# A change to a kernel

A Trainium2 kernel in raw Bass. Each change is traced through the code before it is run; then its result is given, and at the end why.

## The inputs

From the reference program:

~~~python
D_MODEL = 1024
BATCH = 1
SEQ = 256
DEPTH = 2
N_A = DEPTH // 2
N_B = DEPTH - N_A
CONV_W = 3
N_HEADS = 8
HEAD_DIM = D_MODEL // N_HEADS
BLOCK = 256
TOPK = 3
Q_CHUNK = 32
ROT_DIM = HEAD_DIM // 4
ROPE_THETA = 500000.0
MEM_LEN = 256
MEM_HEADS = 4
MEM_HEAD_DIM = D_MODEL // MEM_HEADS
D_FF = ((8 * D_MODEL + 3 * 256 - 1) // (3 * 256)) * 256
EPS = 1e-6
DEPTH_2 = 1
DN_HEADS = 8
DN_HEAD_DIM = 128
DN_WIDTH = DN_HEADS * DN_HEAD_DIM
CONV_K = 5
CHUNK = 64
MLA_HEADS = 8
Q_LORA = 512
KV_LORA = 256
NOPE_DIM = 128
ROPE_DIM = 64
V_DIM = 128
QK_DIM = NOPE_DIM + ROPE_DIM
MLA_WIDTH = MLA_HEADS * V_DIM
ROPE_THETA_2 = 10000.0
Q_BLOCK = 128
N_EXPERTS = 16
CAPACITY_FACTOR = 2
D_EXPERT = 1024
N_BRANCHES = 2
N_MOD = 6
IN_SPLITS = (3 * DN_WIDTH,
             DN_WIDTH,
             2 * DN_HEADS,
             2 * DN_HEADS,
             Q_LORA,
             KV_LORA,
             ROPE_DIM,
             N_BRANCHES * D_MODEL)
N_IN = sum(IN_SPLITS)
def setup_inputs(seed=0):
    out = dict(first_inputs(seed))
    for name, value in second_inputs(seed + 1).items():
        if name != "x":
            out[name + "_2"] = value
    return out
def setup_inputs(seed=0):
    import zlib
    import numpy as np
    out = dict(_drawn_inputs(seed))
    spreads = {}
    factors = {'norm_mem': 8.0,
     'norm_memkv': 8.0,
     'norm_ffn': 3.278,
     'norm_final': 2.714,
     'kv_norm': 8.0,
     'b_mod_2': 4.165,
     'g_mix_2': 5.612,
     'a_log_2': 2.745,
     'dn_o_gain_2': 8.0,
     'q_gain_2': 8.0,
     'w_uq_2': 3.131,
     'kv_gain_2': 8.0,
     'g_ffn_2': 5.005}
    for name, (base, spread) in spreads.items():
        noise = np.random.default_rng([zlib.crc32(name.encode()), seed]).standard_normal(out[name].shape)
        drawn = base * np.exp(spread * noise) if base else spread * noise
        out[name] = __import__('jax').numpy.asarray(drawn.astype(out[name].dtype))
    for name, factor in factors.items():
        out[name] = (out[name] * factor).astype(out[name].dtype)
    return out
~~~

## The kernel

This version passes the check below. Parts that the changes do not touch are left out, as marked.

~~~python
import math
import concourse.bass as bass
import numpy as np
from concourse import mybir
ALU = mybir.AluOpType
ACT = mybir.ActivationFunctionType
F32 = mybir.dt.float32
F32R = mybir.dt.float32r
I32 = mybir.dt.int32
AX_X = mybir.AxisListType.X
P = 128
EPS = 1e-6
# ... lines 13 to 16 left out
BANK = 512
SEQ = 256
D = 1024
KT = D // P
TT = SEQ // P
D_FF = 2816
FT = D_FF // P
ROT = 32
# ... lines 25 to 29 left out
ROPE_2 = 64
# ... lines 31 to 33 left out
TWO_PI = 2.0 * math.pi
# ... lines 35 to 37 left out
ROUND = 1.5 * 2.0**23
class Queue:
    def __init__(self, sem, chain):
        self.sem, self.n, self.ops = sem, 0, []
        self.chain, self.links = chain, 0
    def do(self, fn, *after):
        self.n += 1
        def run(e):
            for sem, value in after:
                e.wait_ge(sem, value)
            fn(e).then_inc(self.sem, 1)
        self.ops.append(run)
        return (self.sem, self.n)
    def raw(self, fn):
        self.ops.append(fn)
class Chain:
    def __init__(self, e, sem, base):
        self.e, self.sem, self.base, self.k = e, sem, base, 0
    def link(self, ins):
        self.k += 1
        ins.then_inc(self.sem, 1)
        self.e.wait_ge(self.sem, self.base + self.k)
def build(nc, A, out, debug=None):
    sbuf_at = {}
    top = [0]
    def place(name, shape, dt, offset=None):
        size = 4 * int(np.prod(shape[1:]))
        if offset is None:
            offset = top[0]
            top[0] += (size + 31) // 32 * 32
        sbuf_at[name] = offset
        return nc.alloc_sbuf_tensor_at(name, list(shape), dt, offset=BASE + offset)
    BASE = (nc.sbuf_base + 63) // 64 * 64
    S = {n: nc.alloc_semaphore(n) for n in (
        "pe_done", "act_done", "dve_done", "pool_done", "sp_done",
        "pe_chain", "act_chain", "dve_chain", "pool_chain",
        "hi_ready", "lo_ready", "chunk_used", "act_evac", "dve_evac")}
# ... lines 75 to 82 left out
    bank = [nc.alloc_psum_tensor(f"bank{b}", [P, BANK], F32) for b in range(8)]
    G = bank[:4]
    X = bank[4:]
# ... lines 86 to 89 left out
    h_hi = place("h_hi", [P, KT, SEQ], F32R)
    h_lo = place("h_lo", [P, KT, SEQ], F32R)
    xn = place("xn", [P, TT, D], F32)
    ident = place("ident", [P, P], F32)
    ones = place("ones", [P, P], F32)
    vcol = place("vcol", [P, 256], F32)
    small = place("small", [P, 192], F32)
    neg_half = place("neg_half", [P, 8], F32)
    swap1 = place("swap1", [ROT, ROT], F32)
    swap2 = place("swap2", [ROPE_2, ROPE_2], F32)
    rope1 = place("rope1", [ROT, 2, SEQ], F32)
    rope2 = place("rope2", [ROPE_2, 2, SEQ], F32)
    a_hi = place("a_hi", [P, FT, SEQ], F32R)
    a_lo = place("a_lo", [P, FT, SEQ], F32R)
    invf = place("invf", [ROPE_2, 2], F32)
    F0 = top[0]
    class Stream:
# ... lines 107 to 113 stand in the diff
        return (S["chunk_used"], RING + st.n)
    def act_evacs():
        return (S["act_evac"], st.evac_a)
    def dve_evacs():
        return (S["dve_evac"], st.evac_v)
    def finish(result=None):
        stored = nc.alloc_semaphore("stored")
        waits = [all_used(), dve_evacs(), act_evacs(), (S["dve_done"], dve.n), (S["pool_done"], pool.n)]
        if debug is not None:
            load_chunks(AHEAD, cols(A["conv_w_in"][0]), st.n)
        def store(e):
            for w in waits:
                e.wait_ge(*w)
            e.dma_start(out[0].rearrange("(t p) d -> p t d", p=P), (x if result is None else result)[:, :, :]).then_inc(stored, 16)
# ... lines 128 to 149 left out
        (dst, src), = parts
        h = dst.shape[1] // 2
        return [(dst[:, 0:h, :], src[:, 0:h, :]), (dst[:, h:2 * h, :], src[:, h:2 * h, :])]
    def load_chunks(n, source, base):
        def run(e):
            def one(c, u):
# ... lines 156 to 158 left out
                for dst, src in halves(source(c, raw[slot])):
                    e.dma_start(dst, src).then_inc(raw_in[slot], 16)
# ... lines 161 to 163 left out
    def hi_split(e, m, slot):
        e.wait_ge(raw_in[slot], (m - slot) * (LANDED // RING) + LANDED)
        e.wait_ge(S["chunk_used"], m + 1)
        e.activation(whi[slot][:, :], raw[slot][:, :], ACT.Copy).then_inc(S["hi_ready"], 1)
    def lo_split(e, m, slot):
        e.wait_ge(S["hi_ready"], m + 1)
        e.wait_ge(S["chunk_used"], m + 1)
        e.tensor_tensor(wlo[slot][:, :], raw[slot][:, :], whi[slot][:, :].bitcast(F32),
                        ALU.subtract).then_inc(S["lo_ready"], 1)
    def first_splits():
        for m in range(AHEAD):
            act.raw(lambda e, m=m: hi_split(e, m, m % RING))
            dve.raw(lambda e, m=m: lo_split(e, m, m % RING))
    def gemm(n, source, pe_chunk, act_chunk=None, dve_chunk=None, ready=(), act_ready=(),
             dve_ready=(), last=False, act_links=0, dve_links=0, pe_free=None, evac_every=True):
# ... lines 179 to 191 stand in the diff
                    if dve_chunk is not None:
                        e.wait_ge(S["dve_evac"], ev + c - 3)
                    else:
                        e.wait_ge(S["act_evac"], ea + c - 3)
# ... lines 196 to 204 left out
        def runner(split, chunk, waits, sem, evbase, links, chain):
            def run(e):
                def one(c, u):
                    splits(e, c, u, split, 0)
                    if chunk is not None:
                        if isinstance(c, int) and c == 0:
                            for s_, v_ in waits:
                                e.wait_ge(s_, v_)
                        e.wait_ge(S["chunk_used"], RING + base + c + 1)
                        ch = Chain(e, chain[0], chain[1] + c * links)
                        chunk(e, c, u, ch).then_inc(sem, 1)
                        assert ch.k == links, (ch.k, links)
                if chunk is not None:
                    for s_, v_ in waits:
                        e.wait_ge(s_, v_)
# ... lines 220 to 225 left out
        act.links += act_links * n
        dve.links += dve_links * n
        if act_chunk is not None:
            st.evac_a += n
# ... lines 230 to 235 stand in the diff
        k = K // P
        def source(c, slot):
            return [(slot[:, 0:k * width].rearrange("p (k n) -> p k n", k=k),
                     v[:, :, bass.ds(c * width + first, width)])]
        return source
    def chain_sources(*pairs):
        def source(c, slot):
            for n_, s_ in pairs:
                if c < n_:
                    return s_(c, slot)
                c -= n_
        return source
    def fm_chunk(bh, bl, width=256, kts=KT):
        def chunk(e, c, u, slot):
# ... lines 250 to 255 stand in the diff
                    ins = e.matmul(dst, wlo[slot][:, lo:hi_], bh[:, k, :], start=False,
                                   stop=(k == kts - 1))
            return ins
        return chunk
    def tm_chunk(bh, bl, width=256, kts=KT):
        def chunk(e, c, u, slot):
# ... lines 262 to 267 stand in the diff
                    e.matmul(dst, bh[:, k, xs], w1, start=False, stop=False)
                    ins = e.matmul(dst, bl[:, k, xs], w0, start=False, stop=(k == kts - 1))
            return ins
        return chunk
# ... lines 272 to 274 left out
    def copy_tm(dst, width=256):
# ... lines 276 to 278 left out
    def add_tm(dst, width=256):
        def chunk(e, c, u, ch):
            d = dst[:, :, bass.ds(c * width, width)]
            return e.tensor_tensor(d, d, G[u][:, :].rearrange("p (t n) -> p t n", t=TT), ALU.add)
        return chunk
# ... lines 284 to 286 left out
    vat, r = {}, 0
    for n_, k_ in VROWS:
        vat[n_] = r
        r += k_
    V1 = r
    vrow = place("vrow", [P, 2, P], F32, offset=sbuf_at["xn"])
    n_misc = 0
    def col(name, k=0):
        return vcol[:, vat[name] + k:vat[name] + k + 1]
# ... lines 296 to 304 stand in the diff
    def load_vectors(e):
        for n_, k_ in VROWS:
            src = A[n_]
            flat = src.rearrange(" ".join("abc"[:len(src.shape)]) + " -> (" + " ".join("abc"[:len(src.shape)]) + ")")
            e.dma_start(vrow[vat[n_]:vat[n_] + k_, 0, :], flat.rearrange("(k p) -> k p", p=P)).then_inc(misc, 16)
        w5 = A["conv_w_2"][0].rearrange("w (k p) -> (w k) p", p=P)
        e.dma_start(vrow[0:CONV2 * 24, 1, :], w5).then_inc(misc, 16)
        e.dma_start(invf[:, :], A["inv_freq"]).then_inc(pos_in, 16)
        for j, nm in enumerate(("positions", "positions_2")):
            e.dma_start(pos_i[:, j, :], A[nm].broadcast_to((ROPE_2, SEQ))).then_inc(pos_in, 16)
# ... lines 315 to 321 left out
    t_id = pool.do(lambda e: e.affine_select(out=ident[:, :], in_=ident[:, :], compare_op=ALU.not_equal,
                                             fill=1.0, base=0, pattern=[[-1, P]], channel_multiplier=1), t)
    for sw, n_ in ((swap1, ROT), (swap2, ROPE_2)):
# ... lines 325 to 330 left out
    t_swap = t
    act.raw(lambda e: e.wait_ge(*t_nh))
    for n_ in range(4):
        act.raw(lambda e, n_=n_: e.activation(small[:, 160 + n_:161 + n_], neg_half[:, 0:1], ACT.Copy).then_inc(S["act_evac"], 1))
        act.raw(lambda e, n_=n_: e.activation(small[:, 164 + n_:165 + n_], neg_half[:, 0:1], ACT.Copy).then_inc(S["chunk_used"], 1))
        dve.raw(lambda e, n_=n_: e.memset(small[:, 168 + n_:169 + n_], 0.0).then_inc(S["dve_evac"], 1))
        dve.raw(lambda e, n_=n_: e.memset(small[:, 172 + n_:173 + n_], 0.0).then_inc(S["lo_ready"], 1))
    first_splits()
    pe.do(lambda e: e.transpose(X[0][:, 0:V1], vrow[0:V1, 0, :], ident[0:V1, 0:V1]), MISC, t_id)
    t = pe.do(lambda e: e.transpose(X[0][:, 128:128 + 120], vrow[0:120, 1, :], ident[0:120, 0:120]))
    dve.do(lambda e: e.tensor_copy(vcol[:, 0:V1], X[0][:, 0:V1]), t)
    t_vcol = dve.do(lambda e: e.tensor_copy(vcol[:, 128:248], X[0][:, 128:248]))
# ... lines 343 to 364 stand in the diff
        slot_of["n"] += 1
        ss, rs = small[:, s0:s0 + 2], small[:, s0 + 2:s0 + 4]
        a_ = dve.do(lambda e: e.tensor_tensor_reduce(
            out=xn[:, 0, 0:width], in0=src[:, 0, :], in1=src[:, 0, :], scale=1.0, scalar=0.0,
            op0=ALU.mult, op1=ALU.add, accum_out=ss[:, 0:1]), *ready)
        b_ = act.do(lambda e: e.activation(xn[:, 1, 0:width], src[:, 1, :], ACT.Square,
                                           accum_out=ss[:, 1:2]), *ready)
# ... lines 372 to 406 stand in the diff
        def scores(h):
            b = h % 2
            w = list(ready) + ([xfree[b]] if xfree[b] else []) + ([t_soft[h - 2]] if h >= 2 else [])
# ... lines 410 to 414 left out
        def softmax(h, ts):
# ... lines 416 to 421 left out
            if causal is not None:
                tm = dve.do(lambda e: e.tensor_tensor(p3[:, :, :], s3, causal[:, :, :], ALU.add), ts, *wfree, *ready)
                src = p3[:, :, :]
                soft_free = tm
            else:
                tm = ts
                src = s3
            t = dve.do(lambda e: e.tensor_reduce(mx, src, AX_X, ALU.max), tm)
            t = dve.do(lambda e: e.tensor_scalar(nb, mx, -scale, None, ALU.mult), t)
            for t_ in range(TT):
                te = act.do(lambda e, t_=t_: e.activation(
# ... lines 433 to 455 left out
        def values(h, tc):
# ... lines 457 to 466 left out
            th = act.do(lambda e: e.activation(a_hi[:, h * kts:(h + 1) * kts, :], o3, ACT.Copy), tok, *free)
            tl = dve.do(lambda e: e.tensor_tensor(a_lo[:, h * kts:(h + 1) * kts, :], o3,
                                                  a_hi[:, h * kts:(h + 1) * kts, :].bitcast(F32),
# ... lines 470 to 475 stand in the diff
        for h in range(heads):
            if h + 1 < heads:
                ts = scores(h + 1)
            tc = turn(h, tp)
# ... lines 480 to 485 stand in the diff
    qT = place("qT", [P, KT, SEQ], F32, offset=F0)
    kT = place("kT", [P, KT, SEQ], F32, offset=F0 + 8192)
    vv = place("vv", [P, TT, D], F32, offset=F0 + 16384)
    mem = place("mem", [P, TT, D], F32, offset=F0 + 24640)
# ... lines 490 to 492 left out
    ht_f = place("ht_f", [P, 2, 2, SEQ], F32, offset=F0 + 38976)
    bc_flat = place("bc_flat", [P, 2 * KT * SEQ], F32, offset=F0)
# ... lines 495 to 501 left out
    mem_in = nc.alloc_semaphore("mem_in")
    def load_mem(e):
        e.dma_start(mem[:, :, :], A["mem"][0].rearrange("(t p) d -> p t d", p=P)).then_inc(mem_in, 16)
    act.raw(load_mem)
    t = pool.do(lambda e: e.memset(causal[:, :, :], 0.0))
    for t_ in range(TT):
# ... lines 508 to 510 left out
    t_causal = t
    def flat(v):
        return v
    th = norm_to_features(x, [(x_in, 16)], lambda k: col("norm_mix", k), None, [])
# ... lines 515 to 522 stand in the diff
        ch.link(e.tensor_tensor(z2, G[u][:, :].rearrange("p (k t) -> p k t", k=2), cT[:, k0:k0 + 2, :], ALU.mult))
        for k in (k0, k0 + 1):
            y = cT[:, k, :]
            for w in range(CONV1):
# ... lines 527 to 529 left out
                else:
                    ch.link(e.scalar_tensor_tensor(out=y, in0=zT[:, k, w:w + SEQ], scalar=wc, in1=y,
                                                   op0=ALU.mult, op1=ALU.add))
        y2 = cT[:, k0:k0 + 2, :]
        ch.link(e.tensor_tensor(y2, y2, bT[:, k0:k0 + 2, :], ALU.mult))
# ... lines 535 to 544 stand in the diff
        gemm(4, cols(W, first=D), tm_chunk(h_hi, h_lo), act_chunk=copy_tm(vv))
        tx = norm_to_features(x, [x_ready], lambda k: col("norm_mem", 8 * l + k), None, [all_used()])
        gemm(4, cols(A["mem_w_q"][l]), fm_chunk(h_hi, h_lo), act_chunk=copy_fm(qT), ready=[tx])
        def score(e, h, t_, dst):
            for k in (2 * h, 2 * h + 1):
                ins = e.matmul(dst, qT[:, k, t_ * P:(t_ + 1) * P], kT[:, k, :], start=(k == 2 * h), stop=(k == 2 * h + 1))
            return ins
        to = attention(4, 2, 256 ** -0.5, score, vv, (pb0, pb1), ptb, [act_evacs(), dve_evacs()], free=[all_used()])
        gemm(4, cols(A["mem_w_o"][l]), tm_chunk(a_hi, a_lo), dve_chunk=add_tm(x), ready=[to], last=last)
    def ffn(l, last=False):
        tx = norm_to_features(x, [dve_evacs()], lambda k: col("norm_ffn", 8 * l + k), None, [all_used()])
# ... lines 556 to 571 left out
        gemm(FT, source, fm_chunk(h_hi, h_lo), act_chunk=act_silu, dve_chunk=dve_gate, dve_links=2,
             ready=[tx], act_ready=[tx], dve_ready=[tx])
# ... lines 574 to 579 left out
        for t_ in range(TT):
            for hf in range(2):
                b = 2 * t_ + hf
                xs = x[:, t_, hf * BANK:(hf + 1) * BANK]
                tok = dve.do(lambda e, b=b, xs=xs: e.tensor_tensor(xs, xs, G[b][:, :], ALU.add), all_used())
# ... lines 585 to 600 left out
        gemm_straight(n, source, chunk, last=last)
    def gemm_straight(n, source, chunk, ready=(), last=False):
# ... lines 603 to 605 left out
        def run_pe(e):
            for sem, value in ready:
                e.wait_ge(sem, value)
# ... lines 609 to 622 left out
    def rope_fm(buf, tiles, tab, swap, rows, ready, tmp):
        n = (tiles + 1) // 2
        f = buf[0:rows, :, :].rearrange("p k t -> p (k t)")
        tf = tmp[0:rows, :, :].rearrange("p k t -> p (k t)")
        for j in range(n):
            kk = min(2, tiles - 2 * j)
            w = list(ready) + ([xfree[j % 4]] if xfree[j % 4] else [])
            cs = slice(j * BANK, j * BANK + kk * SEQ)
            tp = pe.do(lambda e, j=j, cs=cs, kk=kk: e.matmul(X[j % 4][0:rows, 0:kk * SEQ], swap[:, :], f[:, cs],
                                                             start=True, stop=True), *w, t_swap)
            td = dve.do(lambda e, j=j, cs=cs, kk=kk: e.tensor_tensor(
                tf[:, cs].rearrange("p (k t) -> p k t", k=kk),
                X[j % 4][0:rows, 0:kk * SEQ].rearrange("p (k t) -> p k t", k=kk),
                tab[:, 1:2, :].broadcast_to((rows, kk, SEQ)), ALU.mult), tp, t_rope, *ready)
            xfree[j % 4] = td
# ... lines 638 to 644 stand in the diff
    if debug == "ffn0":
# ... lines 646 to 662 stand in the diff
    A0 = sbuf_at["a_hi"]
    XN = sbuf_at["xn"]
    H_IN, DN_W = 4, DN_H * P
    C_Z, C_B, C_CQ, C_CKV, C_KR, C_G = 3072, 4096, 4128, 4640, 4896, 4960
# ... lines 667 to 669 left out
    KEEP = F0 + 43072
    mcol = place("mcol", [P, 4, KT], F32, offset=KEEP)
    dtb = place("dtb", [P, 2, 16], F32, offset=KEEP + 128)
    mod_in, gfin_in = nc.alloc_semaphore("mod_in"), nc.alloc_semaphore("gfin_in")
    def load_late(e):
        for w in (tx, all_used_ffn1):
            e.wait_ge(*w)
        e.dma_start(mod[:, :, :].rearrange("p v d -> p (v d)"),
                    A["b_mod_2"].broadcast_to((P, 6 * D))).then_inc(mod_in, 16)
        e.dma_start(gfin[:, :], A["norm_final"].rearrange("(a d) -> a d", a=1).broadcast_to((P, D))).then_inc(gfin_in, 16)
        for j, nm in enumerate(("a_log_2", "dt_bias_2")):
            e.dma_start(dtb[:, j, :], A[nm].rearrange("a b c -> a (b c)").broadcast_to((P, 16))).then_inc(gfin_in, 16)
# ... lines 682 to 689 left out
    t4 = dve.do(lambda e: e.tensor_tensor(h_lo[:, :, 0:P], cb[:, :, :], h_hi[:, :, 0:P].bitcast(F32), ALU.subtract), t3)
# ... lines 691 to 698 left out
    rs, t = rstd_rows(x, [tx, t4], D, "")
    nfin = []
    for t_ in range(TT):
        nfin.append(dve.do(lambda e, t_=t_, rs=rs: e.scalar_tensor_tensor(
# ... lines 703 to 708 stand in the diff
    t_mod = dve_evacs()
# ... lines 710 to 730 stand in the diff
    vm = place("vm", [P, TT, D], F32, offset=F0 + 24576)
    AU = 14 * SEQ * 4
    lat = place("lat", [P, 6, SEQ], F32, offset=A0 + AU)
    krr = place("krr", [ROPE_2, 1, SEQ], F32, offset=A0 + AU + 6144)
    qr = place("qr", [ROPE_2, 8, SEQ], F32, offset=sbuf_at["a_lo"] + AU)
    ab = place("ab", [P, TT, 32], F32, offset=KEEP + 288)
    gemm(3, cols(Win, first=C_CQ), fm_chunk(h_hi, h_lo), act_chunk=copy_fm(lat[:, :, :]), ready=[th], act_ready=[th])
    def kr_source(c, slot):
        v = Win.rearrange("(k p) n -> p k n", p=P)
        dst = slot[:, 0:KT * 96].rearrange("p (k n) -> p k n", k=KT)
# ... lines 741 to 747 left out
        for t_ in range(TT):
# ... lines 749 to 759 left out
    gemm(1, kr_source, kr_chunk, act_chunk=kr_evac)
# ... lines 761 to 764 left out
    for j, (k0, k1) in enumerate(((0, 4), (4, 6))):
        for k in range(k0, k1):
            tp = pe.do(lambda e, j=j, k=k, k0=k0, k1=k1: e.matmul(X[j][:, 0:SEQ], ones[:, :], sq[:, k, :],
                                                                  start=(k == k0), stop=(k == k1 - 1)), t, xfree[j])
        t2 = dve.do(lambda e, j=j, n_=(k1 - k0) * P: e.tensor_scalar(rl[:, j, :], X[j][:, 0:SEQ], 1.0 / n_, EPS, ALU.mult, ALU.add), tp, th)
        xfree[j] = t2
        t3 = act.do(lambda e, j=j: e.activation(rl[:, j, :], rl[:, j, :], ACT.Sqrt), t2)
        t3 = dve.do(lambda e, j=j: e.reciprocal(rl[:, j, :], rl[:, j, :]), t3)
        for k in range(k0, k1):
            g_ = col("q_gain_2", k) if j == 0 else col("kv_gain_2", k - 4)
            t4 = dve.do(lambda e, j=j, k=k, g_=g_: e.scalar_tensor_tensor(
# ... lines 776 to 778 left out
    def uq_chunk(e, c, u, slot):
# ... lines 780 to 784 left out
        for hh in range(2):
            for (m, o, dst) in ((P, 0, G[u][:, hh * SEQ:(hh + 1) * SEQ]),
                                (64, P, X[c % 2][0:64, hh * SEQ:(hh + 1) * SEQ])):
                for k in range(4):
                    a_ = k * 384 + hh * 192 + o
# ... lines 790 to 810 left out
        for t_ in range(TT):
# ... lines 812 to 827 left out
        xfree[b] = act_evacs()
    t1 = rope_fm(qr, 8, rope2, swap2, ROPE_2, [act_evacs()], xn_rope)
    t1 = rope_fm(krr, 1, rope2, swap2, ROPE_2, [act_evacs(), t1], xn_rope)
# ... lines 831 to 839 left out
    gemm(4, cols(Win, first=C_G + D), tm_chunk(h_hi, h_lo), act_chunk=sig_tm(gat, ACT.Sigmoid), act_ready=[to], ready=[])
# ... lines 841 to 860 left out
    TT_ = place("TT_", [P, TT, NS, CH], F32, offset=A0 + 4096)
# ... lines 862 to 864 left out
    AT = place("AT", [P, TT, NS, CH], F32, offset=A0 + 20480)
# ... lines 866 to 891 left out
        pool.do(lambda e, b=b, cs=cs: e.memset(blk[cs, cs], 1.0), t)
        pool.do(lambda e, b=b, cs=cs: e.memset(hal[cs, b, :], 1.0), t)
        t2 = pool.do(lambda e, b=b, cs=cs: e.memset(tri[cs, :, cs], 1.0), t)
        pool.do(lambda e, cs=cs: e.affine_select(out=id64[cs, :], in_=id64[cs, :], compare_op=ALU.not_equal,
                                                 fill=1.0, base=0, pattern=[[-1, CH]], channel_multiplier=1), t2)
        pool.do(lambda e, cs=cs: e.affine_select(out=tri[cs, 0, cs], in_=tri[cs, 0, cs], compare_op=ALU.is_ge,
                                                 fill=0.0, base=0, pattern=[[1, CH]], channel_multiplier=-1), t2)
        pool.do(lambda e, cs=cs: e.affine_select(out=tri[cs, 1, cs], in_=tri[cs, 1, cs], compare_op=ALU.is_ge,
                                                 fill=0.0, base=0, pattern=[[-1, CH]], channel_multiplier=1), t2)
# ... lines 901 to 922 left out
    t1 = dve.do(lambda e: e.tensor_scalar(s2, s1, -1.0, None, ALU.mult), t)
    t1 = dve.do(lambda e: e.tensor_tensor(s2, s2, s1, ALU.min), t1)
    t1 = act.do(lambda e: e.activation(s2, s2, ACT.Exp), t1)
    t2 = act.do(lambda e: e.activation(dtb[:, 0, :], dtb[:, 0, :], ACT.Exp), (gfin_in, 48))
    t1 = act.do(lambda e: e.activation(s2, s2, ACT.Ln, bias=1.0), t1)
    t1 = dve.do(lambda e: e.scalar_tensor_tensor(out=s1, in0=s1, scalar=0.0, in1=s2, op0=ALU.max, op1=ALU.add), t1, t)
    t1 = dve.do(lambda e: e.scalar_tensor_tensor(out=gg, in0=s1, scalar=-1.0, in1=dtb[:, 0:1, :].broadcast_to((P, TT, 16)),
                                                 op0=ALU.mult, op1=ALU.mult), t1, t2)
    for t_ in range(TT):
# ... lines 932 to 937 left out
        tp = pe.do(lambda e, b=b: e.matmul(X[0][:, 64 + 32 * b:96 + 32 * b], hal[:, b, :], ggf, start=True, stop=True))
    v3 = lambda a_: a_.rearrange("p (t s) -> p t s", t=TT)
    t1 = dve.do(lambda e: e.tensor_copy(gc, v3(X[0][:, 0:32])), tp)
    t2 = dve.do(lambda e: e.tensor_tensor(s1, v3(X[0][:, 32:64]), gc, ALU.subtract), t1)
    t3 = act.do(lambda e: e.activation(glb[:, :, :], X[0][:, 64:128].rearrange("p (b s) -> p b s", b=2), ACT.Exp), tp, t2)
    xfree[0] = t3
    t1 = act.do(lambda e: e.activation(eg, gc, ACT.Exp), t1)
# ... lines 945 to 950 left out
    for grp in range(2):
# ... lines 952 to 982 left out
        gemm(6, conv_source, fm_chunk(h_hi, h_lo), act_chunk=act_pad, dve_chunk=dve_conv, dve_links=9,
             ready=group_free, act_ready=group_free + [tz], dve_ready=[tz])
# ... lines 985 to 998 left out
        for n_, (src, dst) in enumerate(((kf, kt_), (vf, vt_))):
# ... lines 1000 to 1007 left out
        for t_ in range(TT):
# ... lines 1009 to 1015 left out
        for n_, g_ in enumerate((gc, beta)):
            for t_ in range(TT):
                gv = streams(g_, h0)[:, t_, :, :]
                for d_ in range(2):
                    tb_ = dve.do(lambda e, t_=t_, d_=d_, gv=gv: e.tensor_tensor(
# ... lines 1021 to 1027 left out
        for n_, other in enumerate((kf, qf)):
# ... lines 1029 to 1043 left out
        for t_ in range(TT):
# ... lines 1045 to 1056 left out
            tb_ = dve.do(lambda e, t_=t_: e.tensor_tensor(as4(f4(Tm, t_)), as4(f4(Tm, t_)), mk(0), ALU.mult), tb_, t_masks)
            tb_ = dve.do(lambda e, t_=t_: e.tensor_tensor(as4(f4(Tm, t_)), as4(f4(Tm, t_)), g4(t_, 0), ALU.mult), tb_, tqk)
# ... lines 1059 to 1077 left out
        for l in range(1, 6):
# ... lines 1079 to 1098 left out
            for t_ in range(TT):
# ... lines 1100 to 1102 left out
                t_T = dve.do(lambda e, t_=t_: e.tensor_tensor(f4(TT_, t_), f4(TT_, t_), X[t_][:, :].rearrange("p (s j) -> p s j", s=NS), ALU.subtract), tp2)
# ... lines 1104 to 1107 left out
        for step in range(4):
            for d_ in range(2):
# ... lines 1110 to 1162 left out
                if step:
                    t3 = dve.do(lambda e, od=od, w3=w3, d_=d_, b4=b4: e.tensor_tensor(od, w3(G[2 + d_]), b4(eg), ALU.mult), tq, t_tm)
                    t3 = dve.do(lambda e, od=od, w3=w3, d_=d_: e.tensor_tensor(od, od, w3(G[d_]), ALU.add), tin, t3)
# ... lines 1166 to 1169 left out
                else:
                    t3 = pool.do(lambda e, oo=oo, od=od: e.tensor_tensor(oo, oo, od, ALU.add), t3, o_done)
# ... lines 1172 to 1181 left out
    gemm(4, cols(Win, first=C_Z), tm_chunk(h_hi, h_lo), act_chunk=sig_tm(zs, ACT.Silu), ready=t_o, act_ready=t_o)
# ... lines 1183 to 1187 left out
    t = dve.do(lambda e: e.tensor_reduce(rh, osq[:, :, :], AX_X, ALU.add), t)
    t = dve.do(lambda e: e.tensor_scalar(rh, rh, 1.0 / P, EPS, ALU.mult, ALU.add), t)
    t = act.do(lambda e: e.activation(rh, rh, ACT.Sqrt), t)
    t = dve.do(lambda e: e.reciprocal(rh2, rh), t)
# ... lines 1192 to 1197 stand in the diff
                for t_ in range(TT):
                    k = 2 * j + kk
                    tp = pe.do(lambda e, j=j, kk=kk, k=k, t_=t_: e.transpose(
                        X[j][:, kk * SEQ + t_ * P:kk * SEQ + (t_ + 1) * P],
# ... lines 1202 to 1204 left out
            if gain is None:
                th = act.do(lambda e, x3=x3, dsl=dsl: e.activation(a_hi[:, dsl, :], x3, ACT.Copy), tp, *free)
                tl = dve.do(lambda e, x3=x3, dsl=dsl: e.tensor_tensor(a_lo[:, dsl, :], x3, a_hi[:, dsl, :].bitcast(F32), ALU.subtract), th, *free)
            else:
                th = act.do(lambda e, x3=x3, dsl=dsl: e.activation(a_hi[:, dsl, :], x3, ACT.Copy, scale=gain), tp, *free)
                tl = dve.do(lambda e, x3=x3, dsl=dsl: e.scalar_tensor_tensor(
# ... lines 1211 to 1216 stand in the diff
    t_zs_free = t
    gemm(4, cols(Win, first=C_G), tm_chunk(h_hi, h_lo), act_chunk=sig_tm(zs, ACT.Sigmoid), act_ready=[t_zs_free])
    t_gat = act_evacs()
# ... lines 1220 to 1241 left out
    th = norm_to_features(x, [t_x1], lambda k: mcol[:, 3, k:k + 1], lambda k: mcol[:, 2, k:k + 1], [all_used()])
    E, C = N_EXP, CAP
# ... lines 1244 to 1246 left out
    SG = place("SG", [P, TT, E * C], F32, offset=A0 + 4096)
# ... lines 1248 to 1269 left out
                                                        base=b_, pattern=[[-1, C]], channel_multiplier=1), t)
    t_comb = t
    Wr = A["w_router_2"][0].rearrange("(k p) n -> p k n", p=P)
    def r_source(c, slot):
        return [(slot[:, 0:KT * E].rearrange("p (k n) -> p k n", k=KT), Wr)]
    def r_chunk(e, c, u, slot):
        for k in range(KT):
            w0, w1 = whi[slot][:, k * E:(k + 1) * E], wlo[slot][:, k * E:(k + 1) * E]
            e.matmul(G[u][0:E, 0:SEQ], w0, h_hi[:, k, :], start=(k == 0), stop=False)
            e.matmul(G[u][0:E, 0:SEQ], w0, h_lo[:, k, :], start=False, stop=False)
            ins = e.matmul(G[u][0:E, 0:SEQ], w1, h_hi[:, k, :], start=False, stop=(k == KT - 1))
        return ins
    gemm(1, r_source, r_chunk, ready=[th], act_ready=cap_free,
         act_chunk=lambda e, c, u, ch: e.activation(lg[:, :], G[u][0:E, 0:SEQ], ACT.Copy))
    for t_ in range(TT):
        tp = pe.do(lambda e, t_=t_: e.transpose(X[0][:, t_ * E:(t_ + 1) * E], lg[:, t_ * P:(t_ + 1) * P], ident[0:E, 0:E]), act_evacs(), xfree[0])
# ... lines 1286 to 1290 left out
    xfree[0] = t
# ... lines 1292 to 1294 left out
    t_aff = dve.do(lambda e: e.tensor_tensor(a0, a0, col3(sm[:, 2, :]), ALU.mult), t)
    for t_ in range(TT):
        tp = pe.do(lambda e, t_=t_: e.transpose(X[1][0:E, t_ * P:(t_ + 1) * P], a0[:, t_, :], ident[:, :]), t_aff, xfree[1])
    t = dve.do(lambda e: e.tensor_copy(cur[:, 0, :], X[1][0:E, 0:SEQ]), tp, *cap_free)
    xfree[1] = t
    for r_ in range(C // 8):
        a_, b_ = r_ % 2, (r_ + 1) % 2
# ... lines 1302 to 1304 left out
    t1 = dve.do(lambda e: e.memset(lg[:, :], 0.0), act_evacs(), tp)
    t = dve.do(lambda e: e.tensor_tensor_scan(ps[:, :], mk_[:, :], lg[:, :], 0.0, ALU.add, ALU.add), t, t1)
    t = dve.do(lambda e: e.tensor_tensor(ps[:, :], ps[:, :], mk_[:, :], ALU.mult), t)
    for t_ in range(TT):
        tp = pe.do(lambda e, t_=t_: e.transpose(X[0][:, t_ * E:(t_ + 1) * E], ps[:, t_ * P:(t_ + 1) * P], ident[0:E, 0:E]), t, xfree[0])
    t = dve.do(lambda e: e.tensor_copy(a1, l3), tp)
    xfree[0] = t
    e4 = lambda buf, t_: buf[:, t_, :].rearrange("p (e c) -> p e c", e=E)
    for t_ in range(TT):
# ... lines 1314 to 1316 left out
        tb_ = dve.do(lambda e, t_=t_: e.tensor_tensor(
            e4(SG, t_), e4(Sa, t_), a0[:, t_, :].rearrange("p (e a) -> p e a", a=1).broadcast_to((P, E, C)), ALU.mult), ta)
    for k in range(KT):
        b = k % 4
        for t_ in range(TT):
            tp = pe.do(lambda e, b=b, k=k, t_=t_: e.matmul(X[b][:, :], xn[:, t_, k * P:(k + 1) * P], Sa[:, t_, :],
                                                           start=(t_ == 0), stop=(t_ == 1)), ta, tb_, xfree[b])
        xfree[b] = act.do(lambda e, b=b, k=k: e.activation(xeT[:, k, :], X[b][:, :], ACT.Identity,
                                                           bias=mcol[:, 2, k:k + 1], scale=mcol[:, 3, k:k + 1]), tp, *cap_free)
    t_xe = xfree[3]
    for g_ in range(E // 4):
        for t_ in range(TT):
            tp = pe.do(lambda e, g_=g_, t_=t_: e.transpose(X[g_ % 4][:, t_ * P:(t_ + 1) * P], SG[:, t_, g_ * P:(g_ + 1) * P], ident[:, :]), tb_, xfree[g_ % 4])
# ... lines 1330 to 1333 left out
    sx, sgu, scb, shd, sdn, sye = (nc.alloc_semaphore(n_) for n_ in
# ... lines 1335 to 1353 left out
    def sp_experts(e):
        def load(W_, x_, m, j):
            slot = (base + j) % RING
            e.wait_ge(S["lo_ready"], m + j + 1)
            for dst, src in halves([(raw[slot][:, :].rearrange("p (k n) -> p k n", k=KT),
                                     W_[:, bass.ds(x_, 1), :, j * 256:(j + 1) * 256].rearrange("p a k n -> p (a k) n"))]):
                e.dma_start(dst, src).then_inc(raw_in[slot], 16)
# ... lines 1361 to 1416 left out
    def act_experts(e):
# ... lines 1418 to 1420 left out
        def sp_(m, j, n_=1):
# ... lines 1422 to 1424 left out
        def xe_hi(x_, q):
            e.wait_ge(S["chunk_used"], RING + m_gu(x_) + 0 - (4 if not (isinstance(x_, int) and x_ == 0) else 0))
            e.activation(xes[q % 2][:, :, 0:C], xeT[:, :, bass.ds(x_ * C, C)], ACT.Copy).then_inc(echain_a, 1)
        def step(x_, q, first):
# ... lines 1429 to 1435 left out
            e.activation(gus[:, 0, BANK:D], G[1][0:64, :], ACT.Copy).then_inc(sgu, 1)
# ... lines 1437 to 1449 left out
        def xe_next(x_, q):
            if isinstance(x_, int) and x_ == E - 1:
                return
            e.activation(xes[(q + 1) % 2][:, :, 0:C], xeT[:, :, bass.ds(x_ * C + C, C)], ACT.Copy).then_inc(echain_a, 1)
# ... lines 1454 to 1529 left out
    for t_ in range(TT):
# ... lines 1531 to 1545 left out
    for t_ in range(TT):
        dve.do(lambda e, t_=t_, rs=rs: e.scalar_tensor_tensor(
            out=x[:, t_, :], in0=x[:, t_, :], scalar=rs[:, t_:t_ + 1], in1=gf2[:, :],
            op0=ALU.mult, op1=ALU.mult), t, (g2_in, 16))
# ... lines 1550 to 1561 left out
    arrays, A = {}, {}
    for name, value in list(inputs.items()) + list(constants().items()):
        a = np.ascontiguousarray(value)
        arrays[f"in_{name}_dram"] = a
        A[name] = nc.dram_tensor(f"in_{name}_dram", a.shape, mybir.dt.from_np(a.dtype), kind="ExternalInput").ap()
# ... lines 1567 to 1570 left out
~~~

## The check

Each version is built for the chip and then run in the instruction-level simulator with its race detector on. The run must end, and the outputs must be finite and agree with the reference within bounds. A version can fail by a data race, a semaphore race, a deadlock, NaN or inf, wrong values, a read of memory that it has not written, or a refusal by the build. The simulator fills memory that was never written with NaN and refuses most reads of bytes that still belong to an earlier tile.

## Change 1, to the kernel above

~~~diff
--- before.py
+++ after.py
@@ -107,7 +107,7 @@
         n = 0
         evac_a = 4
         evac_v = 4
-        split = 0
+        tiles = None
     st = Stream()
     TOTAL = [None]
     def all_used():
@@ -179,13 +179,16 @@
         base = st.n
         ea, ev = st.evac_a, st.evac_v
         load_chunks(n, source, base)
+        tiles = [tiles_of[r] for r in ready if r in tiles_of]
         def run_pe(e):
             for sem, value in ready:
-                e.wait_ge(sem, value)
+                if (sem, value) not in tiles_of:
+                    e.wait_ge(sem, value)
             e.wait_ge(S["act_evac"], ea)
             e.wait_ge(S["dve_evac"], ev)
             def one(c, u):
                 slot = (base + u) % RING
+                st.tiles = tiles[0] if tiles and u == 0 else None
                 e.wait_ge(S["hi_ready"], base + c + 1)
                 e.wait_ge(S["lo_ready"], RING + base + c + 1)
                 if evac_every:
@@ -230,6 +233,10 @@
         if dve_chunk is not None:
             st.evac_v += n
         st.n += n
+    tiles_of = {}
+    def wait_tile(e, k):
+        if st.tiles is not None and (k == 0 or st.tiles[k] != st.tiles[k - 1]):
+            e.wait_ge(*st.tiles[k])
     def cols(W, width=256, first=0):
         K = W.shape[0]
         v = W.rearrange("(k p) n -> p k n", p=P)
@@ -250,6 +257,8 @@
             for f in range(width // P):
                 dst = G[u][:, f * SEQ:(f + 1) * SEQ]
                 for k in range(kts):
+                    if f == 0:
+                        wait_tile(e, k)
                     lo, hi_ = k * width + f * P, k * width + (f + 1) * P
                     e.matmul(dst, whi[slot][:, lo:hi_], bh[:, k, :], start=(k == 0), stop=False)
                     e.matmul(dst, whi[slot][:, lo:hi_], bl[:, k, :], start=False, stop=False)
@@ -262,6 +271,8 @@
             for t in range(TT):
                 dst = G[u][:, t * width:(t + 1) * width]
                 for k in range(kts):
+                    if t == 0:
+                        wait_tile(e, k)
                     xs = slice(t * P, (t + 1) * P)
                     w0, w1 = whi[slot][:, k * width:(k + 1) * width], wlo[slot][:, k * width:(k + 1) * width]
                     e.matmul(dst, bh[:, k, xs], w0, start=(k == 0), stop=False)
@@ -296,9 +307,9 @@
     misc = nc.alloc_semaphore("vectors_in")
     x_in = nc.alloc_semaphore("x_in")
     pos_in = nc.alloc_semaphore("positions_in")
-    pos_i = place("pos_i", [ROPE_2, 2, SEQ], I32, offset=F0)
-    pos_f = place("pos_f", [ROPE_2, 2, SEQ], F32, offset=F0 + 2048)
-    ang = place("ang", [ROPE_2, 4, SEQ], F32, offset=F0 + 4096)
+    pos_i = place("pos_i", [ROPE_2, 2, SEQ], I32, offset=sbuf_at["a_hi"])
+    pos_f = place("pos_f", [ROPE_2, 2, SEQ], F32, offset=sbuf_at["a_hi"] + 2048)
+    ang = place("ang", [ROPE_2, 8, SEQ], F32, offset=sbuf_at["a_hi"] + 4096)
     def load_x(e):
         e.dma_start(x[:, :, :], A["x"][0].rearrange("(t p) d -> p t d", p=P)).then_inc(x_in, 16)
     act.raw(load_x)
@@ -343,22 +354,20 @@
     xfree = {0: t_vcol, 1: None, 2: None, 3: None}
     def w5col(w, k):
         return vcol[:, 128 + w * 24 + k:129 + w * 24 + k]
-    for j, (tab, n_) in enumerate(((rope1, ROT), (rope2, ROPE_2))):
-        tp_ = dve.do(lambda e, j=j: e.tensor_copy(pos_f[:, j, :], pos_i[:, j, :]), (pos_in, 48))
-        t = dve.do(lambda e, j=j: e.tensor_scalar(ang[:, 0, :], pos_f[:, j, :], invf[:, j:j + 1], None, ALU.mult), tp_, t)
+    t = t_swap
+    for j in range(2):
+        tp_ = pool.do(lambda e, j=j: e.tensor_copy(pos_f[:, j, :], pos_i[:, j, :]), (pos_in, 48))
+        t = pool.do(lambda e, j=j: e.tensor_scalar(ang[:, 0, :], pos_f[:, j, :], invf[:, j:j + 1], None, ALU.mult), tp_, t)
         for q, shift in ((0, 0.25), (1, 0.0)):
-            t = dve.do(lambda e, q=q, s_=shift: e.tensor_scalar(ang[:, 1, :], ang[:, 0, :], 1.0 / TWO_PI, s_, ALU.mult, ALU.add), t)
-            t = dve.do(lambda e: e.tensor_scalar(ang[:, 2, :], ang[:, 1, :], ROUND, None, ALU.add), t)
-            t = dve.do(lambda e: e.tensor_scalar(ang[:, 1, :], ang[:, 2, :], -ROUND, None, ALU.add), t)
-            src = 0
+            t = pool.do(lambda e, s_=shift: e.tensor_scalar(ang[:, 1, :], ang[:, 0, :], 1.0 / TWO_PI, s_, ALU.mult, ALU.add), t)
+            t = pool.do(lambda e: e.tensor_scalar(ang[:, 2, :], ang[:, 1, :], ROUND, None, ALU.add), t)
+            t = pool.do(lambda e: e.tensor_scalar(ang[:, 1, :], ang[:, 2, :], -ROUND, None, ALU.add), t)
             for part, (a_, b_) in zip((TP1, TP2, TP3), ((0, 2), (2, 3), (3, 2))):
-                t = dve.do(lambda e, p_=part, a_=a_, b_=b_: e.scalar_tensor_tensor(
-                    out=ang[:, b_, :], in0=ang[:, 1, :], scalar=-p_, in1=ang[:, a_, :],
-                    op0=ALU.mult, op1=ALU.add), t)
-            t = dve.do(lambda e, s_=shift: e.tensor_scalar(ang[:, 3, :], ang[:, 2, :], s_ * TWO_PI, 3.1415925, ALU.add, ALU.min), t)
-            t = dve.do(lambda e: e.tensor_scalar(ang[:, 2, :], ang[:, 3, :], -3.1415925, None, ALU.max), t)
-            t = act.do(lambda e, q=q, tab=tab, n_=n_: e.activation(tab[:, q, :], ang[0:n_, 2, :], ACT.Sin), t)
-    t_rope = t
+                t = pool.do(lambda e, p_=part, b_=b_: e.tensor_scalar(ang[:, b_, :], ang[:, 1, :], -p_, None, ALU.mult), t)
+                t = pool.do(lambda e, a_=a_, b_=b_: e.tensor_tensor(ang[:, b_, :], ang[:, b_, :], ang[:, a_, :], ALU.add), t)
+            t = pool.do(lambda e, s_=shift: e.tensor_scalar(ang[:, 3, :], ang[:, 2, :], s_ * TWO_PI, 3.1415925, ALU.add, ALU.min), t)
+            t = pool.do(lambda e, j=j, q=q: e.tensor_scalar(ang[:, 4 + 2 * j + q, :], ang[:, 3, :], -3.1415925, None, ALU.max), t)
+    t_ang = t
     slot_of = {"n": 0}
     def rstd_rows(src, ready, width, tag):
         s0 = (slot_of["n"] % 8) * 8
@@ -372,35 +381,54 @@
         t = dve.do(lambda e: e.tensor_scalar(rs, ss, 1.0 / width, EPS, ALU.mult, ALU.add), a_, b_)
         t = pool.do(lambda e: e.tensor_tensor(ss, rs, neg_half[:, 0:2], ALU.pow), t, t_nh)
         return ss, t
-    def norm_to_features(src, ready, gain, bias, free, dst=(h_hi, h_lo), xt=None):
+    def norm_rows(src, ready):
         rs, t = rstd_rows(src, ready, D, "")
         t0 = dve.do(lambda e: e.tensor_scalar(xn[:, 0, :], src[:, 0, :], rs[:, 0:1], None, ALU.mult), t)
         t1 = act.do(lambda e: e.activation(xn[:, 1, :], src[:, 1, :], ACT.Copy, scale=rs[:, 1:2]), t)
-        tls = {}
+        return [t0, t1]
+    def turn_rows(src, ready):
+        toks = []
         for j in range(KT // 2):
-            xt = ht_f[:, j % 2, :, :]
-            war = [tls[j - 2]] if j >= 2 else []
+            w = list(ready) + [t_id] + ([xfree[j]] if xfree[j] else [])
             for kk in range(2):
                 for t_ in range(TT):
                     k = 2 * j + kk
-                    w = [t0, t1, t_id] + ([xfree[j]] if xfree[j] else [])
                     tp = pe.do(lambda e, j=j, kk=kk, k=k, t_=t_: e.transpose(
                         X[j][:, kk * SEQ + t_ * P:kk * SEQ + (t_ + 1) * P],
-                        xn[:, t_, k * P:(k + 1) * P], ident[:, :]), *w)
+                        src[:, t_, k * P:(k + 1) * P], ident[:, :]), *w)
+                    w = []
+            toks.append(tp)
+        return toks
+    def split_features(toks, gain, bias, free, also=()):
+        tls = []
+        for j in range(KT // 2):
+            tp = toks[j]
+            if bias is None:
+                for kk in range(2):
+                    k, xj = 2 * j + kk, X[j][:, kk * SEQ:(kk + 1) * SEQ]
+                    th = act.do(lambda e, k=k, xj=xj: e.activation(h_hi[:, k, :], xj, ACT.Copy, scale=gain(k)),
+                                tp, t_vcol, *free)
+                    tl = dve.do(lambda e, k=k, xj=xj: e.scalar_tensor_tensor(
+                        out=h_lo[:, k, :], in0=xj, scalar=gain(k), in1=h_hi[:, k, :].bitcast(F32),
+                        op0=ALU.mult, op1=ALU.subtract), th)
+                xfree[j] = tl
+                tls += [tl, tl]
+                continue
+            xt = ht_f[:, j % 2, :, :]
+            war = [tls[2 * j - 4]] if j >= 2 else []
             for kk in range(2):
                 k = 2 * j + kk
-                g_, b_ = gain(k), (bias(k) if bias else None)
-                te = dve.do(lambda e, j=j, kk=kk, k=k, g_=g_, b_=b_, xt=xt: e.tensor_scalar(
-                    xt[:, kk, :], X[j][:, kk * SEQ:(kk + 1) * SEQ], g_, b_, ALU.mult,
-                    *((ALU.add,) if bias else ())), tp, t_vcol, *war)
+                te = dve.do(lambda e, j=j, kk=kk, k=k, xt=xt: e.tensor_scalar(
+                    xt[:, kk, :], X[j][:, kk * SEQ:(kk + 1) * SEQ], gain(k), bias(k), ALU.mult, ALU.add), tp, *also, *war)
             xfree[j] = te
-            th = act.do(lambda e, j=j, xt=xt: e.activation(dst[0][:, 2 * j:2 * j + 2, :], xt, ACT.Copy),
-                        te, *free)
+            th = act.do(lambda e, j=j, xt=xt: e.activation(h_hi[:, 2 * j:2 * j + 2, :], xt, ACT.Copy), te, *free)
             tl = dve.do(lambda e, j=j, xt=xt: e.tensor_tensor(
-                dst[1][:, 2 * j:2 * j + 2, :], xt,
-                dst[0][:, 2 * j:2 * j + 2, :].bitcast(F32), ALU.subtract), th)
-            tls[j] = tl
-        return tl
+                h_lo[:, 2 * j:2 * j + 2, :], xt, h_hi[:, 2 * j:2 * j + 2, :].bitcast(F32), ALU.subtract), th)
+            tls += [tl, tl]
+        tiles_of[tls[-1]] = tls
+        return tls[-1]
+    def norm_to_features(src, ready, gain, bias, free):
+        return split_features(turn_rows(xn, norm_rows(src, ready)), gain, bias, free)
     def attention(heads, kts, scale, score, v, pbuf, ptbuf, ready, causal=None, free=(), dh=None):
         t_soft, t_pt, t_pv, t_fin = {}, {}, {}, {}
         sc0 = 64
@@ -470,6 +498,7 @@
                                                   ALU.subtract), th, *free)
             xfree[3] = tl
             return tl
+        tls = []
         ts = scores(0)
         tp = softmax(0, ts)
         xfree_s = {}
@@ -480,6 +509,8 @@
             if h + 1 < heads:
                 tp = softmax(h + 1, ts)
             tl = values(h, tc)
+            tls += [tl] * kts
+        tiles_of[tl] = tls
         xfree[0] = xfree[1] = t_soft[heads - 1]
         return tl
     xn_rope = place("xn_rope", [P, KT, SEQ], F32, offset=sbuf_at["xn"])
@@ -515,8 +546,12 @@
     t_z0 = pool.do(lambda e: e.memset(zT[:, :, 0:CONV1 - 1], 0.0))
     W = A["conv_w_in"][0]
     gemm(8, cols(W), fm_chunk(h_hi, h_lo), act_chunk=lambda e, c, u, ch: e.activation(
-        bc_flat[:, bass.ds(c * BANK, BANK)], G[u][:, :], ACT.Copy), ready=[th], act_ready=[t_rope])
+        bc_flat[:, bass.ds(c * BANK, BANK)], G[u][:, :], ACT.Copy), ready=[th])
     t_bc = act_evacs()
+    for j, (tab, n_) in enumerate(((rope1, ROT), (rope2, ROPE_2))):
+        for q in range(2):
+            t_rope = act.do(lambda e, j=j, q=q, tab=tab, n_=n_: e.activation(tab[:, q, :], ang[0:n_, 4 + 2 * j + q, :], ACT.Sin), t_ang)
+    mem_rows = norm_rows(mem, [(mem_in, 16), th])
     def conv_chunk(e, c, u, ch):
         k0 = 2 * c
         z2 = zT[:, k0:k0 + 2, CONV1 - 1:PADZ]
@@ -535,10 +570,11 @@
         ch.link(e.tensor_copy(a_hi[:, k0:k0 + 2, :], y2))
         return e.tensor_tensor(a_lo[:, k0:k0 + 2, :], y2, a_hi[:, k0:k0 + 2, :].bitcast(F32), ALU.subtract)
     gemm(4, cols(W, first=2 * D), fm_chunk(h_hi, h_lo), dve_chunk=conv_chunk, dve_links=9,
-         dve_ready=[t_bc, t_z0])
-    gemm(4, cols(A["conv_w_out"][0]), tm_chunk(a_hi, a_lo), dve_chunk=add_tm(x), ready=[dve_evacs()])
-    def mem_attention(l, x_ready, last=False):
-        tm_ = norm_to_features(mem, [(mem_in, 16), act_evacs(), dve_evacs()], lambda k: col("norm_memkv", 8 * l + k), None, [all_used()])
+         dve_ready=[t_bc, t_z0, t_rope])
+    t_conv_out = dve_evacs()
+    t_memkv = split_features(turn_rows(xn, mem_rows), lambda k: col("norm_memkv", k), None, [all_used()])
+    gemm(4, cols(A["conv_w_out"][0]), tm_chunk(a_hi, a_lo), dve_chunk=add_tm(x), ready=[t_conv_out])
+    def mem_attention(l, x_ready, tm_, last=False):
         W = A["mem_w_kv"][l]
         gemm(4, cols(W), fm_chunk(h_hi, h_lo), act_chunk=copy_fm(kT), ready=[tm_],
              act_ready=[x_ready])
@@ -638,7 +674,7 @@
         b3 = buf[0:rows, 0:tiles, :]
         t = dve.do(lambda e: e.tensor_tensor(b3, b3, tab[:, 0:1, :].broadcast_to((rows, tiles, SEQ)), ALU.mult), td, tp)
         return dve.do(lambda e: e.tensor_tensor(b3, b3, tmp[0:rows, 0:tiles, :], ALU.add), t)
-    mem_attention(0, dve_evacs())
+    mem_attention(0, dve_evacs(), t_memkv)
     if debug == "mem0":
         return finish()
     tx = ffn(0)
@@ -646,17 +682,18 @@
         return finish()
     th = norm_to_features(x, [tx], lambda k: col("kv_norm", k), None, [all_used()])
     gemm(4, cols(A["w_kv"]), fm_chunk(h_hi, h_lo), act_chunk=copy_fm(kT), ready=[th])
+    t1 = rope_fm(kT, KT, rope1, swap1, ROT, [act_evacs(), th], xn_rope)
     gemm(4, cols(A["w_kv"], first=D), tm_chunk(h_hi, h_lo), act_chunk=copy_tm(vv))
-    th = norm_to_features(x, [tx], lambda k: col("norm_mix", 8 + k), None, [all_used()])
+    th = norm_to_features(x, [tx, t1], lambda k: col("norm_mix", 8 + k), None, [all_used()])
     gemm(4, cols(A["moba_w_q"][0]), fm_chunk(h_hi, h_lo), act_chunk=copy_fm(qT), ready=[th])
-    t1 = rope_fm(kT, KT, rope1, swap1, ROT, [act_evacs()], xn_rope)
-    t1 = rope_fm(qT, KT, rope1, swap1, ROT, [act_evacs(), t1], xn_rope)
+    t1 = rope_fm(qT, KT, rope1, swap1, ROT, [act_evacs(), t1, th], xn_rope)
+    t_memkv = norm_to_features(mem, [(mem_in, 16), t1], lambda k: col("norm_memkv", 8 + k), None, [all_used()])
     def score1(e, h, t_, dst):
         return e.matmul(dst, qT[:, h, t_ * P:(t_ + 1) * P], kT[:, h, :], start=True, stop=True)
     to = attention(8, 1, 128 ** -0.5, score1, vv, (pb0, pb1), ptb, [act_evacs(), t1, t_causal],
                    causal=causal, free=[all_used()])
     gemm(4, cols(A["moba_w_o"][0]), tm_chunk(a_hi, a_lo), dve_chunk=add_tm(x), ready=[to])
-    mem_attention(1, dve_evacs())
+    mem_attention(1, dve_evacs(), t_memkv)
     tx = ffn(1)
     if debug == "first":
         return finish()
@@ -703,6 +740,7 @@
             out=x[:, t_, :], in0=x[:, t_, :], scalar=rs[:, t_:t_ + 1], in1=gfin[:, :],
             op0=ALU.mult, op1=ALU.mult), t, (gfin_in, 48)))
     t_x0 = nfin[-1]
+    turned = turn_rows(xn, norm_rows(x, [t_x0, t4]))
     gemm(24, cols(A["w_mod_2"][0]), mod_chunk, ready=[t4], dve_ready=[(mod_in, 16)],
          dve_chunk=lambda e, c, u, ch: e.tensor_tensor(
              mflat[:, bass.ds(c * 256, 256)], mflat[:, bass.ds(c * 256, 256)], G[u][:, 0:256], ALU.add))
@@ -710,21 +748,23 @@
     dg = place("dg", [P, KT, P], F32, offset=XN + 4096)
     if debug == "x0":
         return finish()
-    tcol = None
-    for j, v_ in enumerate((0, 1, 3, 4)):
-        t = dve.do(lambda e, v_=v_: e.tensor_tensor(
+    def columns(j, v_, gain, after):
+        t = dve.do(lambda e: e.tensor_tensor(
             dg[:, :, :], mod[:, v_, :].rearrange("p (k q) -> p k q", k=KT),
-            ident[:, :].rearrange("p (a q) -> p a q", a=1).broadcast_to((P, KT, P)), ALU.mult),
-            t_mod, t_id, *([tcol] if tcol else [t_x0]))
-        tcol = dve.do(lambda e, j=j: e.tensor_reduce(mcol[:, j, :], dg[:, :, :], AX_X, ALU.add), t)
-    for j, nm in ((1, "g_mix_2"), (3, "g_ffn_2")):
-        tcol = dve.do(lambda e, j=j, nm=nm: e.scalar_tensor_tensor(
-            out=mcol[:, j, :], in0=mcol[:, j, :], scalar=1.0, in1=vcol[:, vat[nm]:vat[nm] + KT],
-            op0=ALU.add, op1=ALU.mult), tcol)
+            ident[:, :].rearrange("p (a q) -> p a q", a=1).broadcast_to((P, KT, P)), ALU.mult), t_mod, t_id, *after)
+        t = dve.do(lambda e: e.tensor_reduce(mcol[:, j, :], dg[:, :, :], AX_X, ALU.add), t)
+        if gain:
+            t = dve.do(lambda e: e.scalar_tensor_tensor(
+                out=mcol[:, j, :], in0=mcol[:, j, :], scalar=1.0, in1=vcol[:, vat[gain]:vat[gain] + KT],
+                op0=ALU.add, op1=ALU.mult), t)
+        return t
+    tcol = columns(0, 0, None, turned)
+    tcol = columns(1, 1, "g_mix_2", [tcol])
+    th = split_features(turned, lambda k: mcol[:, 1, k:k + 1], lambda k: mcol[:, 0, k:k + 1], [all_used()], also=[tcol])
+    tcol = columns(2, 3, None, [tcol])
+    tcol = columns(3, 4, "g_ffn_2", [tcol])
     tg = dve.do(lambda e: e.tensor_copy(gt[:, 0, :], mod[:, 2, :]), t_mod)
     tg = dve.do(lambda e: e.tensor_copy(gt[:, 1, :], mod[:, 5, :]), t_mod)
-    th = norm_to_features(x, [t_x0, tcol, tg], lambda k: mcol[:, 1, k:k + 1], lambda k: mcol[:, 0, k:k + 1],
-                          [all_used()])
     Win = A["w_in_2"][0]
     qn = place("qn", [P, 8, SEQ], F32, offset=F0 + 8192)
     kn = place("kn", [P, 8, SEQ], F32, offset=F0 + 16384)
@@ -1192,6 +1232,7 @@
     t = dve.do(lambda e: e.tensor_tensor(of, of, rh2.rearrange("p (s a) -> p s a", a=1).broadcast_to((P, 16, P)), ALU.mult), t)
     t = dve.do(lambda e: e.tensor_tensor(of, of, zs[:, :, :].rearrange("p t (h d) -> p (t h) d", h=8), ALU.mult), t, act_evacs())
     def to_features(src, ready, gain, free):
+        tls = []
         for j in range(KT // 2):
             w = list(ready) + [xfree[j]]
             for kk in range(2):
@@ -1211,6 +1252,8 @@
                     out=a_lo[:, dsl, :], in0=x3, scalar=gain, in1=a_hi[:, dsl, :].bitcast(F32),
                     op0=ALU.mult, op1=ALU.subtract), th, *free)
             xfree[j] = tl
+            tls += [tl, tl]
+        tiles_of[tl] = tls
         return tl
     ov = o_all[:, :, :, :].rearrange("p t h d -> p t (h d)")
     tf = to_features(ov, [t], col("dn_o_gain_2"), t_o)
~~~

### Trace

1. Hunks in order.
- Stream and `gemm`: `st.tiles` is added, and `run_pe` skips any ready token found in `tiles_of`.
- `wait_tile`, called in `fm_chunk` (f == 0) and `tm_chunk` (t == 0).
- `pos_i`, `pos_f`, `ang` move from F0 to `a_hi`; `ang` grows to 8 slots.
- Rope angles move from Vector to Pool; the Sin calls come after the first gemm.
- The norm splits into `norm_rows`, `turn_rows` and `split_features`, touching `xn`, X[0..3], `h_hi`, `h_lo`.
- `attention` and `to_features` register tiles.
- `mem_rows` and `t_memkv` are hoisted; `mem_attention` takes `tm_`.
- Rope of `kT` moves up; the layer 1 memory norm moves ahead of attention.
- `turned` precedes the 24-chunk mod gemm; `columns` replaces the loops.

2. Do the moved rope buffers fit? `pos_i` covers a_hi+0..2047, `pos_f` +2048..4095, `ang` +4096..12287. `a_hi` has 22·256·4 = 22528 bytes. Its first other writer printed is `conv_chunk`, bytes 0..8191 over its four chunks. Its `dve_ready` now holds `t_rope`, the last Sin, which waited for `t_ang`, the last Pool op. That closes the reuse. `act_ready=[t_rope]` left the first gemm, but F0 no longer holds these buffers.

3. Is the Pool arithmetic the same? The reductions (0→2), (2→3), (3→2) each become a product into slot b, then an add of slot a; a ≠ b every time. The clipped value lands in 4+2j+q, slots 4, 5, 6, 7, and Sin reads those same slots. Each Pool op waits for the previous token; `pos_in` at 48 counts three DMAs. No operand is in PSUM, which Pool cannot access.

4. Is `xn` safe for `mem_rows`? Its ready list holds `th`, the last `h_lo` write of the x norm, which follows the final transposes; PE completes in order, so every `xn` read is over. `zT` is left out, but `bc_flat` covers F0..+16383 and `mem` starts at +24640, and the reduced rows go only to `xn`. `split_features` for memory waits for `all_used()` taken after the conv gemm, so the old `h_hi` readers are done. The x norm that rewrites `xn` waits for `x_ready`, the output adds, whose matmuls follow the memory transposes on PE. This closes.

5. `split_features` without bias, j = 0. The loop issues:
- Scalar kk=0: reads X[0][:, 0:256], writes `h_hi[:, 0, :]`, waits `tp, t_vcol, *free`.
- Vector kk=0: reads X[0][:, 0:256], waits for `th` of kk=0.
- Scalar kk=1: reads X[0][:, 256:512], waits only `tp, t_vcol, *free`.
Is there an order between Vector kk=0 and Scalar kk=1? Both become free once Scalar kk=0 completes. Scalar kk=1 has no wait on the `tl` of kk=0. Both read bank X[0] in all four quadrants. The Trainium skill's PSUM page says any two of the three engines on one bank and quadrant at once raise PSUM_COLLISION, two reads included and disjoint columns included. The removed form had Vector alone reading X[j], with Scalar reading `ht_f` from SBUF. The same overlap recurs for j = 1, 2, 3 and in each norm without bias.

6. Do `fm_chunk` and `tm_chunk` cover the skipped wait? With tls = [a,a,b,b,c,c,d,d], `wait_tile` fires at k = 0, 2, 4, 6 in slot u == 0, before the first matmul of that k. Chunk 0 thus waits for all tiles; later chunks follow on PE, whose matmuls keep program order. Attention registers `[tl] * kts` per head: 4·2 = 8 or 8·1 = 8 entries. Correct for these two.

7. Does every gemm with a registered token use one of these chunks? The router does not. `th = norm_to_features(x, [t_x1], ...)` registers `th`. Then comes `gemm(1, r_source, r_chunk, ready=[th], ...)`. In `run_pe`, `if (sem, value) not in tiles_of` is false, so that wait is never emitted. `st.tiles` is set, but `r_chunk` goes straight to `e.matmul(G[u][0:E, 0:SEQ], w0, h_hi[:, k, :], ...)` and never calls `wait_tile`.

8. Could another wait cover it? `act_evac >= ea` and `dve_evac >= ev` count earlier gemm evacuations; the norm's ops raise `act_done` and `dve_done`. `hi_ready` and `lo_ready` concern weight chunks, and the Stream helper works ahead: `first_splits` does AHEAD chunks before any gemm and `load_chunks` is given the earlier count. Chunk `base` is thus split before this gemm, not after the norm. `act_ready=cap_free` constrains Scalar only. PE order gives only that the transposes precede; the h writes depend on those transposes and come later on Scalar and Vector. The router's reads of `h_hi` and `h_lo` are therefore unordered against eight tiles being written.

9. The mod section: `turned` holds X[0..3] across the 24 chunks, which accumulate in G as the evacuation shows. `dg` at XN+4096 is written after `turned`, so the transposes have read `xn`. The bias branch evacuates X by Vector alone and waits for `also=[tcol]`; `ht_f` reuse waits for `tls[2j-4]`, for j = 2 entry 0, the right token. The placement of `mod` is left out.

10. Rope moves: `rope_fm(kT, ...)` waits for `act_evacs()` and `th`, so `xn_rope` is free; the next norm carries `t1`; the layer 1 memory norm waits for the query rope's `t1`. No wait cycle appears here: each of these waits names work queued earlier.

11. Two faults of one class. First in time is the Scalar and Vector bank overlap in the first norm, where Scalar kk=1 and Vector kk=0 start on the same event. The router's missing wait for `th` is independent of how read pairs are treated and nothing printed closes it. The expected failure is a race report, before any value comparison.

Verdict before the run: it fails with a data race (chance of passing: 4 in 100).

### Result

The version failed with a data race.

~~~text
PsumBankConflict: PSUM bank conflict (core 0): DVE READ(bank4) and the earlier Activation READ(bank4) both use PSUM bank 4, partitions 0-31, and nothing orders them: the earlier instruction is Activation instruction #32 and engine DVE is only synchronized with Activation instructions through #31.
Prior Instruction I-12964 : ACT Activation wait:S[dve_done]>=2 out=[dt.float32r@h_hi_62_set+256:[[2048, 128], [1, 256]]] in=[dt.float32@bank4_set+256:[[512, 128], [1, 256]], 0, dt.float32@vcol_67_set+1:[[256, 128], [1, 1]], 0] func=ActivationFunctionType.Copy  update:S[act_done]++1
Current Instruction I-15519 : DVE TensorScalarPtr wait:S[act_done]>=3 out=[dt.float32r@h_lo_63_set:[[2048, 128], [1, 256]]] in=[dt.float32@bank4_set:[[512, 128], [1, 256]], dt.float32@vcol_67_set:[[256, 128], [1, 1]], dt.float32@h_hi_62_set:[[2048, 128], [1, 256]]] op0=AluOpType.mult reverse0=False op1=AluOpType.subtract reverse1=False apply_transpose=False is_tensor_scalar_addr=False is_scalar_tensor_tensor=True is_tensor_tensor_scan=False negate_second_output=False  update:S[dve_done]++1
~~~

## Trying a fix

Steps 5 and 7 found the printed slips. Activation #32 (kk=1, columns 256 on) and DVE (kk=0, act_done 3) read bank4, X[0]. Both Scalar reads must precede Vector's. `r_chunk` needs `wait_tile`. Separately, the reads of `mod` through `tg` now come after `th`, and the placement of `mod` is left out.

~~~diff
--- before.py
+++ after.py
@@ -409,4 +409,6 @@
                     th = act.do(lambda e, k=k, xj=xj: e.activation(h_hi[:, k, :], xj, ACT.Copy, scale=gain(k)),
                                 tp, t_vcol, *free)
+                for kk in range(2):
+                    k, xj = 2 * j + kk, X[j][:, kk * SEQ:(kk + 1) * SEQ]
                     tl = dve.do(lambda e, k=k, xj=xj: e.scalar_tensor_tensor(
                         out=h_lo[:, k, :], in0=xj, scalar=gain(k), in1=h_hi[:, k, :].bitcast(F32),
@@ -775,5 +777,5 @@
     qr = place("qr", [ROPE_2, 8, SEQ], F32, offset=sbuf_at["a_lo"] + AU)
     ab = place("ab", [P, TT, 32], F32, offset=KEEP + 288)
-    gemm(3, cols(Win, first=C_CQ), fm_chunk(h_hi, h_lo), act_chunk=copy_fm(lat[:, :, :]), ready=[th], act_ready=[th])
+    gemm(3, cols(Win, first=C_CQ), fm_chunk(h_hi, h_lo), act_chunk=copy_fm(lat[:, :, :]), ready=[th], act_ready=[th, tg])
     def kr_source(c, slot):
         v = Win.rearrange("(k p) n -> p k n", p=P)
@@ -1318,4 +1320,5 @@
     def r_chunk(e, c, u, slot):
         for k in range(KT):
+            wait_tile(e, k)
             w0, w1 = whi[slot][:, k * E:(k + 1) * E], wlo[slot][:, k * E:(k + 1) * E]
             e.matmul(G[u][0:E, 0:SEQ], w0, h_hi[:, k, :], start=(k == 0), stop=False)
~~~

Both Vector subtractions of a bank now wait for its second Scalar copy, and `xfree[j]` still marks the last read. The router waits for each pair of tiles before reading it. Waiting for `tg` restores an order that the old norm's ready list gave, and `tg` waits for nothing in that gemm, so no cycle arises. The remaining risk is another hoisted read or write whose buffer placement is left out, hidden so far by the early report. Chance of passing: 74 in 100.

The patched version passed the check.

The run confirms that ordering both Scalar reads before Vector's closes the bank fault. It is a cure, not run on a chip. "Both Scalar reads must precede Vector's" is too strong: Scalar kk=1 waiting for Vector kk=0 would serve too. The overlap on one bank is given up. No run tested the `wait_tile` or `tg` lines alone. The `tg` wait rests on a guess at where `mod` is placed, and may be more order than needed.

## Why change 1 failed

Rule: two engines may not be on one PSUM bank and quadrant together, reads and disjoint columns included; the Trainium skill's page on PSUM states it. Before the change only Vector read `X[j]` in this norm, while Scalar read `ht_f` in SBUF. The router's rule is that a wait skipped in `run_pe` has to be made by the chunk; the plain wait for `th` stood there before. On a chip, the page measured the error and mostly wrong data for colliding readers.

The trace in hindsight. The forecast of the trace was right, and step 5 decided it.

Step 4 has a false phrase: "the reduced rows go only to `xn`". `rstd_rows` also writes its sums through `accum_out` into `small`. The step's conclusion about `mem` still stands. Step 3 says that each Pool op waits for the previous token, which is false for the two `tensor_copy` calls into `pos_f`: they wait only for `(pos_in, 48)`. Each writes its own slot `j`, so that conclusion stands too. Step 5 says that both instructions become free once Scalar kk=0 completes, and step 11 that they start on the same event. That holds for Vector kk=0 alone: Scalar kk=1 waits only for `tp`, `t_vcol` and `free`, and stands behind Scalar kk=0 by queue order. The finding of step 5 stands, since neither instruction waits for the other.

The router fault of steps 7 and 8 follows from the code, though step 8 leaned partly on left-out split lines. Its failure was never run, since the first report came earlier. The patched version adds `wait_tile(e, k)` and passes, which does not show what the line does alone. Step 9 left the placement of `mod` open; the passing run does not settle whether the added `tg` wait is needed.

To carry over. When a change lets two engines use the same quadrant of one PSUM bank, reads and disjoint columns included, check that a wait on one side or the other orders every such pair, including an instruction already queued for the next half.
